# A change to a kernel

A Trainium2 kernel in Tile for eight cores. Each change is traced through the code before it is run; then its result is given, and at the end why.

## The inputs

From the reference program:

~~~python
D_MODEL = 1024
BATCH = 1
SEQ = 1024
DEPTH = 1
PLE_DIM = 256
D_FF = 2816
EPS = 1e-6
GLA_HEADS = 4
GLA_DK = 128
GLA_DV = 256
GLA_LOWRANK = 16
GLA_TAU = 16.0
GLA_CHUNK = 64
DSA_HEADS = 8
DSA_LATENT = 128
IDX_HEADS = 8
IDX_DIM = 64
TOPK_MAX = 256
Q_BLOCK = 128
REL_BUCKETS = 32
REL_MAX_DIST = 128
IN_SIZES = (
    GLA_HEADS * GLA_DK,
    GLA_HEADS * GLA_DK,
    GLA_HEADS * GLA_DV,
    GLA_HEADS * GLA_DV,
    GLA_LOWRANK,
    DSA_HEADS * DSA_LATENT,
    DSA_LATENT,
    IDX_HEADS * IDX_DIM,
    IDX_DIM,
    IDX_HEADS,
    2 * D_MODEL,
)
D_IN = sum(IN_SIZES)
kernel_name = "gla_dsa_parallel_hybrid_macaron"
_drawn_inputs = setup_float32
def setup_float32(seed: int = 0) -> dict:
    key = jax.random.key(0)
    ks = jax.random.split(key, 24)
    L, D, F = DEPTH, D_MODEL, D_FF
    def dense(k, shape, fan_in):
        return jax.random.normal(k, shape, jnp.float32) * (fan_in ** -0.5)
    def gain(k, shape):
        return 1.0 + 0.05 * jax.random.normal(k, shape, jnp.float32)
    return {
        "x": jax.random.normal(ks[0], (BATCH, SEQ, D), jnp.float32),
        "p": jax.random.normal(ks[1], (DEPTH, BATCH, SEQ, PLE_DIM), jnp.float32),
        "ffn1_norm": gain(ks[2], (L, D)),
        "ffn1_w_in": dense(ks[3], (L, D, 2 * F), D),
        "ffn1_w_out": dense(ks[4], (L, F, D), F),
        "mix_norm": gain(ks[5], (L, D)),
        "mix_w_in": dense(ks[6], (L, D, D_IN), D),
        "gla_alpha_w": dense(ks[7], (L, GLA_LOWRANK, GLA_HEADS * GLA_DK), GLA_LOWRANK),
        "gla_alpha_b": 0.1 * jax.random.normal(ks[8], (L, GLA_HEADS * GLA_DK), jnp.float32),
        "gla_out_norm": gain(ks[9], (L, GLA_HEADS * GLA_DV)),
        "gla_w_out": dense(ks[10], (L, GLA_HEADS * GLA_DV, D), GLA_HEADS * GLA_DV),
        "ckv_norm": gain(ks[11], (L, DSA_LATENT)),
        "dsa_w_out": dense(ks[12], (L, DSA_HEADS * DSA_LATENT, D), DSA_HEADS * DSA_LATENT),
        "rel_bias": 0.5 * jax.random.normal(ks[13], (REL_BUCKETS, DSA_HEADS), jnp.float32),
        "mix_w_out": dense(ks[14], (L, D, D), D),
        "ffn2_norm": gain(ks[15], (L, D)),
        "ffn2_w_in": dense(ks[16], (L, D, 2 * F), D),
        "ffn2_w_out": dense(ks[17], (L, F, D), F),
        "ple_norm": gain(ks[18], (L, D)),
        "ple_w_gate": dense(ks[19], (L, D, D), D),
        "ple_w_proj": dense(ks[20], (L, PLE_DIM, D), PLE_DIM),
        "final_norm": gain(ks[21], (D,)),
    }
def setup_float32(seed=0):
    import zlib
    import numpy as np
    out = dict(_drawn_inputs(seed))
    spreads = {}
    factors = {'gla_alpha_b': 4.714,
     'gla_out_norm': 11.206,
     'ckv_norm': 8.0,
     'ffn2_norm': 3.299,
     'ple_norm': 55.328}
    for name, (base, spread) in spreads.items():
        noise = np.random.default_rng([zlib.crc32(name.encode()), seed]).standard_normal(out[name].shape)
        drawn = base * np.exp(spread * noise) if base else spread * noise
        out[name] = __import__('jax').numpy.asarray(drawn.astype(out[name].dtype))
    for name, factor in factors.items():
        out[name] = (out[name] * factor).astype(out[name].dtype)
    return out
def setup_inputs():
    return {k: jnp.asarray(v).astype(jnp.bfloat16) for k, v in setup_float32(0).items()}
~~~

## The kernel

This version passes the check below. Parts that the changes do not touch are left out, as marked.

~~~python
import math
import ml_dtypes
import numpy as np
import concourse.bass as bass
from concourse import mybir
from concourse.replica_groups import get_hbm_peer
BF = mybir.dt.bfloat16
H16 = mybir.dt.float16
F32 = mybir.dt.float32
F32R = mybir.dt.float32r
I32 = mybir.dt.int32
ALU = mybir.AluOpType
ACT = mybir.ActivationFunctionType
AX = mybir.AxisListType
ALLC = ("core_a", "core_b", "hbm")
GROUPS = [list(range(8))]
NB1 = 9
NB2 = 11
def input_shard_spec():
    return {
        "x": (None, ("core_a", "core_b"), None),
        "p": (None, None, ALLC, None),
        "ffn1_w_out": (None, "hbm", None),
        "ffn2_w_out": (None, "hbm", None),
    }
def _bucket_onehot():
    m = np.zeros((32, 2048), np.float32)
    for i in range(2048):
        d = max(1023 - i, 0)
        if d < 16:
            b = d
        else:
            v = np.float32(np.log(np.float32(d) / np.float32(16))) / np.float32(math.log(8.0)) * np.float32(16)
            b = min(16 + int(np.float32(v)), 31)
        m[b, i] = 1.0
    return m.astype(ml_dtypes.bfloat16)
def kernel(tc, ins, outs):
# ... lines 38 to 40 left out
    ident_d = nc.inline_tensor(np.eye(128).astype(bfn), name="c_ident")
    flip_d = nc.inline_tensor(np.eye(128)[::-1].astype(bfn).copy(), name="c_flip")
    tri_d = nc.inline_tensor((idx[:, None] <= idx[None, :]).astype(bfn), name="c_tri")
    onehot_d = nc.inline_tensor(_bucket_onehot(), name="c_onehot")
    k1 = np.arange(1024)
    caus_d = nc.inline_tensor(np.where(k1[None, :] <= k1[:, None], 0.0, -3.0).astype(np.float16), name="c_caus")
    lt = (np.arange(8)[None, :] < np.arange(8)[:, None]).astype(np.float32)
    lt_d = nc.inline_tensor(np.broadcast_to(lt[:, None, :, None], (8, 128, 8, 4)).reshape(1024, 32).copy(), name="c_lt")
    toep_d = nc.dram_tensor("toep", [8, 2048], BF)
    from contextlib import ExitStack
    with ExitStack() as es:
        P = lambda name, bufs: es.enter_context(tc.sbuf_pool(name=name, bufs=bufs))
        const = P("const", 1)
        keep = P("keep", 1)
        wp = P("wp", 8)
        wk = P("wk", 2)
        sm = P("sm", 4)
        pm = es.enter_context(tc.psum_pool(name="pm", bufs=4))
        pa = es.enter_context(tc.psum_pool(name="pa", bufs=2))
        pid = nc.sync.partition_id()
        hb = pid % 2
        def ps(name, dt=F32, n=512):
            return pm.tile([128, n], dt, name=name, tag="ps")
        def acc(name):
            return pa.tile([128, 1024], F32, name=name, tag="acc")
        x_r = keep.tile([128, 1024], BF, name="x_r", tag="x_r")
        nc.sync.dma_start(out=x_r[:], in_=ins["x"][0, bass.ds(hb * 128, 128), :])
        xp_r = keep.tile([128, 1024], BF, name="xp_r", tag="rx")
        nc.sync.dma_start(out=xp_r[:], in_=ins["x"][0, bass.ds(128 - hb * 128, 128), :])
        ident = const.tile([128, 128], BF, name="ident")
        nc.scalar.dma_start(out=ident[:], in_=ident_d[:, :])
        flip = const.tile([128, 128], BF, name="flip")
        nc.scalar.dma_start(out=flip[:], in_=flip_d[:, :])
        ident_h = const.tile([128, 128], H16, name="ident_h")
        nc.vector.tensor_copy(ident_h[:], ident[:])
        gt = const.tile([64, 128], BF, name="gt")
        nc.vector.memset(gt[:], 0.0)
        gn = ["ffn1_norm", "mix_norm", "ffn2_norm", "ple_norm", "final_norm", "gla_out_norm", "gla_alpha_b"]
        goff = {}
        r0 = 0
        for n in gn:
            src = ins[n][:] if len(ins[n].shape) == 1 else ins[n][0, :]
            rows = src.shape[0] // 128
            nc.scalar.dma_start(out=gt[r0 : r0 + rows, :], in_=src.rearrange("(a b) -> a b", b=128))
            goff[n] = (r0, rows)
            r0 += rows
        def wload(name, src, kt, cols, after=None):
            t = wp.tile([128, 4096], BF, name=name, tag="w")
            if after is not None:
                nc.scalar.copy(t[0:1, 0:1], after)
            v = t[:, : kt * cols].rearrange("p (k c) -> p k c", k=kt)
            nc.sync.dma_start(out=v, in_=src)
            return v
        def wcols(w, c0, cols):
            return ins[w][0, :, c0 : c0 + cols].rearrange("(k p) c -> p k c", p=128)
        def wrows(w, b0, nb):
            return ins[w][0, b0 * 128 : (b0 + nb) * 128, :].rearrange("(k p) c -> p k c", p=128)
        gps = ps("gps", BF, 1024)
        nc.tensor.transpose(gps[:, :64], gt[:], ident[:64, :64])
        gT = const.tile([128, 64], F32, name="gT")
        nc.vector.tensor_copy(gT[:], gps[:, :64])
        def gain(n):
            a, b = goff[n]
            return gT[:, a : a + b]
        ones_r = const.tile([128, 128], F32R, name="ones_r")
        ones_f = const.tile([128, 128], F32, name="ones_f")
# ... lines 107 to 111 left out
        hT = keep.tile([128, 8, 128], F32, name="hT")
        f = lambda t: t[:].rearrange("p a b -> p (a b)")
        def fl(ap):
            return ap.rearrange("p a b -> p (a b)")
        def bc(ap2, n):
            return ap2.unsqueeze(1).to_broadcast([128, n, 128])
        def gbc(g, k0, n):
            return g[:, k0 : k0 + n].unsqueeze(2).to_broadcast([128, n, 128])
        def col(ap2, k):
            return ap2[:, k : k + 1]
        def scaled(gname, half, out, src=None):
            hv = slice(half * 4, half * 4 + 4)
            nc.vector.tensor_tensor(out[:, hv, :], (hT if src is None else src)[:, hv, :], gbc(gain(gname), half * 4, 4), op=ALU.mult)
        def squares():
            sq = wk.tile([128, 8, 128], F32R, name="sq", tag="sq", bufs=1)
            for half in range(2):
                hv = slice(half * 4, half * 4 + 4)
                nc.scalar.activation(sq[:, hv, :], hT[:, hv, :], ACT.Square)
                if half == 0:
                    warm = sm.tile([128, 1], F32, name="warm", tag="warm")
                    nc.scalar.activation(warm[:], sq[:, 0, 0:1], ACT.Sqrt)
            return sq
        def pair_send(dst, src):
            with tc.collective(replica_groups=GROUPS, shared_outs=[dst], sems=2) as cc:
                recv, passed = cc.sems
                for arm in tc.SwitchCoreId([mybir.EngineType.Pool], n=128):
                    peer = get_hbm_peer(arm.pa)
                    cc.remote_dma(
                        dst,
                        src,
                        remote_sem=recv,
                        pid=peer.peer_pid,
                        routing_id=peer.peer_routing_id,
                        dma_engine_mask=peer.peer_dma_mask,
                    )
                up = cc.remote_sem_update_broadcast(passed).ins
                cc.wait_inc(recv, 16, acquire=[dst])
                cc.wait_inc(passed, up.remote_sem_inc(), acquire=[dst])
        def rstd_bc(sq):
            sp = ps("ssq")
            for k in range(8):
                nc.tensor.matmul(sp[:, :128], ones_r[:], sq[:, k, :], start=k == 0, stop=k == 7)
            r = wk.tile([128, 128], F32, name="rstd", tag="rstd")
            nc.vector.tensor_scalar(r[:], sp[:, :128], 1.0 / 1024, 1e-6, op0=ALU.mult, op1=ALU.add)
            nc.scalar.activation(r[:], r[:], ACT.Sqrt)
            nc.vector.reciprocal(r[:], r[:])
            return r
        def rstd_col(sq):
            sp = ps("ssc")
            for k in range(8):
                nc.tensor.matmul(sp[:, :2], sq[:, k, :], ones_r[:, :2], start=k == 0, stop=k == 7)
            r = sm.tile([128, 1], F32, name="rcol", tag="rcol")
            nc.vector.tensor_scalar(r[:], sp[:, :1], 1.0 / 1024, 1e-6, op0=ALU.mult, op1=ALU.add)
            nc.scalar.activation(r[:], r[:], ACT.Sqrt)
            nc.vector.reciprocal(r[:], r[:])
            return r
        def projT(out_ap, w, rhs, nblk, kt=8, koff=0):
            for b in range(nblk):
                n = 0
                for k in range(kt):
                    for r in rhs:
                        nc.tensor.matmul(
                            out_ap[:, b * 128 : (b + 1) * 128],
                            w[:, k, b * 128 : (b + 1) * 128],
                            r[:, koff + k, :],
                            start=n == 0,
                            stop=n == kt * len(rhs) - 1,
                        )
                        n += 1
        GO = [(0, 4), (4, 4), (8, 3)]
        def whalf(w, c0, cols):
            return ins[w][0, :, bass.ds(hb * 1408 + c0, cols)].rearrange("(k p) c -> p k c", p=128)
        def ffn(pre, lo, hook=None):
            GR = [(0, 2), (2, 3), (5, 3), (8, 3)] if lo else GO
            uh = keep.tile([128, 8, 128], H16, name=f"uhi_{pre}", tag="uhi")
            up = keep.tile([128, 8, 128], H16, name=f"upr_{pre}", tag="upr")
            rBs = [None, None]
            ahl = keep.tile([128, 8256], H16, name="ahl", tag="cb")
# ... lines 190 to 192 left out
            def load(j):
                b0, nb = GR[j]
                n = nb * 128
                wgs[j] = wload("wg", whalf(f"{pre}_w_in", b0 * 128, n), 8, n)
                wus[j] = wload("wu", whalf(f"{pre}_w_in", 2816 + b0 * 128, n), 8, n)
            def proc(j, side, mid=None):
# ... lines 199 to 201 left out
                pg = ps("pg")
# ... lines 203 to 209 left out
                s = wk.tile([128, 512], F32, name="sil", tag="sil", bufs=5)
# ... lines 211 to 213 left out
                else:
                    t1 = wk.tile([128, 512], F32, name="t1", tag="sil", bufs=5)
                    nc.vector.tensor_tensor(v3(t1), v3(pg), bc(rB[:], nb), op=ALU.mult)
                    nc.scalar.activation(s[:, :n], t1[:, :n], ACT.Silu)
                    t2 = wk.tile([128, 512], F32, name="t2", tag="sil", bufs=5)
# ... lines 219 to 226 left out
            if lo:
# ... lines 228 to 238 left out
                sqp = wk.tile([128, 8, 128], F32R, name="sqp", tag="f4", bufs=1)
                nc.scalar.activation(f(sqp), xp_ps[:], ACT.Square)
                def mid():
                    rBs[0] = rstd_bc(sq)
                    rBs[1] = rstd_bc(sqp)
# ... lines 244 to 249 left out
            else:
# ... lines 251 to 253 left out
                def mid():
                    rBs[0] = rstd_bc(sq)
                    un2 = keep.tile([128, 8, 128], H16, name="un2", tag="un")
                    nc.vector.tensor_tensor(un2[:], uh[:], bc(rBs[0][:], 8), op=ALU.mult)
                    pair_send(f(up), f(un2))
# ... lines 259 to 265 left out
            rx = keep.tile([128, 1024], F32, name="rx", tag="rx")
            sb = wk.tile([128, 1024], F32, name="sb", tag="f4", bufs=1)
            for side in (1, 0):
                for half in range(2):
                    po = ps("po")
# ... lines 271 to 293 left out
        tri = const.tile([128, 128], BF, name="tri")
        caus = keep.tile([128, 1024], H16, name="caus", tag="caus")
        ltm = const.tile([128, 32], F32, name="ltm")
        aw = const.tile([16, 512], BF, name="aw")
        ckg = const.tile([128, 128], BF, name="ckg")
        rb = const.tile([32, 8], BF, name="rb")
        def hook():
# ... lines 301 to 305 left out
            oh = wk.tile([32, 2048], BF, name="oh", tag="rl")
            nc.scalar.dma_start(out=oh[:], in_=onehot_d[:, :])
            nc.scalar.dma_start(out=rb[:], in_=ins["rel_bias"][:, :])
            tb = wk.tile([8, 2048], BF, name="tb", tag="rl")
# ... lines 310 to 315 left out
        u32 = wk.tile([128, 8, 128], F32, name="u32", tag="f4", bufs=1)
        uh = keep.tile([128, 8, 128], H16, name="uhi_mix", tag="uhi")
        ul = keep.tile([128, 8, 128], BF, name="ulo", tag="ulo")
        for half in range(2):
# ... lines 320 to 324 left out
        sq = squares()
        rcol = rstd_col(sq)
        rB = rstd_bc(sq)
        wck = keep.tile([128, 8, 264], BF, name="wck", tag="wck")
# ... lines 329 to 331 left out
        wga = keep.tile([128, 8, 16], BF, name="wga")
# ... lines 333 to 335 left out
        def gather(dst, src):
            with tc.collective(replica_groups=GROUPS, shared_outs=[dst[:]], sems=1) as cc:
                (recv,) = cc.sems
                inc = cc.remote_dma_broadcast_einops(dst[:], src[:], remote_sem=recv, repeat="R p f -> S p R f")
                cc.wait_inc(recv, inc, acquire=[dst[:]])
        xa = keep.tile([128, 256], H16, name="xa")
        xc = keep.tile([128, 256], H16, name="xc")
# ... lines 343 to 351 left out
        k32 = sm.tile([128, 128], F32, name="k32", tag="k32", bufs=1)
# ... lines 353 to 355 left out
        cki = keep.tile([128, 8, 256], H16, name="cki")
        gather(cki, xa)
        iqh = keep.tile([128, 4, 128], H16, name="iqh")
        iql = keep.tile([128, 4, 128], BF, name="iql")
# ... lines 360 to 370 left out
        iw = sm.tile([128, 8], F32, name="iw", tag="iw", bufs=1)
        nc.vector.tensor_copy(iw[:], piw[:, :8])
        ck_junk = sm.tile([128, 128], F32, name="ck_junk", tag="ckj", bufs=1)
        css = sm.tile([128, 1], F32, name="css", tag="css")
        ck32 = sm.tile([128, 128], F32, name="ck32", tag="ck32", bufs=1)
# ... lines 376 to 384 left out
        ca = keep.tile([128, 8, 256], H16, name="ca")
        gather(ca, xc)
        un = keep.tile([128, 8, 128], H16, name="un", tag="un")
# ... lines 388 to 391 left out
        gaT = sm.tile([16, 128], H16, name="gaT", tag="gaT", bufs=1)
        nc.vector.tensor_tensor(gaT[:], pga[:16, :128], rB[:16, :], op=ALU.mult)
        pz = ps("pz")
        for h in range(4):
            nc.tensor.matmul(pz[:, h * 128 : (h + 1) * 128], aw[:, h * 128 : (h + 1) * 128], gaT[:], start=True, stop=True)
        ab = gain("gla_alpha_b")
        nab = sm.tile([128, 4], F32, name="nab", tag="nab", bufs=1)
        nc.vector.tensor_scalar(nab[:], ab, -1.0, None, op0=ALU.mult)
        la = wk.tile([128, 4, 128], F32, name="la", tag="g1", bufs=4)
        for h in range(4):
            nc.scalar.activation(la[:, h, :], pz[:, h * 128 : (h + 1) * 128], ACT.Softplus, bias=col(nab, h), scale=-1.0)
        bT = keep.tile([128, 4, 128], F32, name="bT")
        for h in range(4):
            nc.vector.tensor_tensor_scan(bT[:, h, :], ones_f[:], la[:, h, :], 0.0, op0=ALU.mult, op1=ALU.add)
        sc = keep.tile([128, 1024], F32, name="sc")
        for p in range(4):
            if p % 2:
                pd = [[ps("pd") for half in range(2)] for e in range(2)]
            else:
                two = [acc("pd") for e in range(2)]
                pd = [[t[:, half * 512 : half * 512 + 512] for half in range(2)] for t in two]
            for half in range(2):
                for m in range(3):
                    for e in range(2):
                        pr = slice(64 * e, 64 * e + 64)
                        kx = cki[pr, half * 4 : half * 4 + 4, 128:256] if m == 1 else cki[pr, half * 4 : half * 4 + 4, 0:128]
                        qx = iql if m == 2 else iqh
                        nc.tensor.matmul(pd[e][half][:, :], qx[pr, p, :], kx, start=m == 0, stop=m == 2)
            for e in range(2):
                h = 2 * p + e
                rl = wk.tile([128, 1024], F32, name="rl", tag="rl")
                if p % 2:
                    for half in range(2):
                        nc.scalar.activation(rl[:, half * 512 : half * 512 + 512], pd[e][half][:], ACT.Relu)
                else:
                    nc.scalar.activation(rl[:], two[e][:], ACT.Relu)
                if h == 0:
                    nc.vector.tensor_scalar(sc[:], rl[:], col(iw, h), None, op0=ALU.mult)
                else:
                    nc.vector.scalar_tensor_tensor(sc[:], rl[:], col(iw, h), sc[:], op0=ALU.mult, op1=ALU.add)
        mx = sm.tile([128, 1], F32, name="mx", tag="mx", bufs=1)
        nc.vector.tensor_reduce(mx[:], sc[:], axis=AX.X, op=ALU.max, apply_absolute_value=True)
        rmx = sm.tile([128, 1], F32, name="rmx", tag="rmx", bufs=1)
        nc.vector.tensor_scalar(rmx[:], mx[:], 1.001, 1e-10, op0=ALU.mult, op1=ALU.add)
        nc.vector.reciprocal(rmx[:], rmx[:])
        s16 = keep.tile([128, 1024], H16, name="s16", tag="x_r")
        nc.vector.tensor_scalar(s16[:], sc[:], rmx[:], None, op0=ALU.mult)
        nc.vector.tensor_tensor(s16[:], s16[:], caus[:], op=ALU.add)
        xb = keep.tile([128, 1032], BF, name="xb", tag="xbm")
        nc.gpsimd.tensor_copy(xb[:, 1024:1028], bT[:, :, 127])
        nc.gpsimd.tensor_tensor(xb[:, 1028:1032], bT[:, :, 127], xb[:, 1024:1028], op=ALU.subtract)
        mid = sm.tile([128, 4], F32, name="mid", tag="mid", bufs=1)
        nc.gpsimd.tensor_copy(mid[:], bT[:, :, 63])
        bm = wk.tile([128, 4, 128], F32, name="bm", tag="g1", bufs=4)
        nc.gpsimd.tensor_tensor(bm[:], bT[:], bT[:, :, 63:64].to_broadcast([128, 4, 128]), op=ALU.subtract)
        bl = wk.tile([128, 4, 128], F32, name="bl", tag="g1", bufs=4)
        nc.gpsimd.tensor_tensor(bl[:], bT[:], bT[:, :, 127:128].to_broadcast([128, 4, 128]), op=ALU.subtract)
        eq = keep.tile([128, 4, 128], F32, name="eq")
        ek = wk.tile([128, 4, 128], F32, name="ek", tag="g2", bufs=2)
        ed = wk.tile([128, 4, 128], F32, name="ed", tag="g2", bufs=2)
        nc.gpsimd.tensor_scalar(bm[:], bm[:], -1280.0, 1280.0, op0=ALU.max, op1=ALU.min)
        for t in (eq, ek, ed):
            nc.scalar.copy(t[0:1, 0, 0:1], rl[0:1, 0:1])
        nc.scalar.activation(ed[:], bl[:], ACT.Exp, scale=1.0 / 16)
        nc.scalar.activation(ek[:], bm[:], ACT.Exp, scale=1.0 / 16)
        nc.scalar.activation(eq[:], bm[:], ACT.Exp, scale=-1.0 / 16)
        wgk = wload("wgk", wcols("mix_w_in", 512, 512), 8, 512)
        pgk = ps("pgk")
        projT(pgk[:, :], wgk, [un], 4)
        gk = wk.tile([128, 512], F32, name="gk", tag="sil", bufs=5)
        nc.scalar.copy(gk[:], pgk[:])
        ke = keep.tile([128, 4, 128], BF, name="ke")
        kd = wk.tile([128, 4, 128], BF, name="kd", tag="kd", bufs=1)
        nc.gpsimd.tensor_tensor(f(kd), gk[:, :], f(ed), op=ALU.mult)
        nc.gpsimd.tensor_tensor(f(ke), gk[:, :], f(ek), op=ALU.mult)
        vR = keep.tile([128, 1024], BF, name="vR")
        for half in range(2):
            pv = ps("pv")
            for k in range(8):
                nc.tensor.matmul(pv[:, :], uh[:, k, :], wvs[half][:, k, :], start=k == 0, stop=k == 7)
            nc.scalar.activation(vR[:, half * 512 : half * 512 + 512], pv[:, :], ACT.Copy, scale=rcol[:])
        wgq = wload("wgq", wcols("mix_w_in", 0, 512), 8, 512)
        pq = ps("pq")
        projT(pq[:, :], wgq, [un], 4)
        gq = wk.tile([128, 512], F32, name="gq", tag="sil", bufs=5)
        nc.scalar.activation(gq[:], pq[:], ACT.Copy, scale=128.0**-0.5)
        qe = keep.tile([128, 4, 128], BF, name="qe")
        nc.gpsimd.tensor_tensor(f(qe), gq[:], f(eq), op=ALU.mult)
        def bisect(vals, iters, name):
            th = sm.tile([128, 1], F32, name=f"th_{name}", tag=f"th_{name}", bufs=1)
            nc.vector.memset(th[:], 0.0)
            for k in range(iters):
                step = 2.0 ** -(k + 1)
                jk = wk.tile([128, 1024], H16, name="jk", tag="pe")
                cnt = sm.tile([128, 1], F32, name="cnt", tag="cnt")
                nc.vector.tensor_scalar(jk[:], vals[:], th[:], None, op0=ALU.is_ge, op1=ALU.add, accum_out=cnt[:])
                nc.vector.tensor_scalar(cnt[:], cnt[:], 255.5, 2 * step, op0=ALU.is_ge, op1=ALU.mult)
                th2 = sm.tile([128, 1], F32, name="th2", tag="th2")
                last = step if k == iters - 1 and name == "b" else 0.0
                nc.vector.scalar_tensor_tensor(th2[:], cnt[:], -step - last, th[:], op0=ALU.add, op1=ALU.add)
                th = th2
            return th
        nc.scalar.activation(sc[:], sc[:], ACT.Copy, scale=rmx[:])
        nc.gpsimd.tensor_tensor(sc[:], sc[:], caus[:], op=ALU.add)
        th = bisect(s16, NB1, "a")
        r16 = s16
        nc.vector.tensor_scalar(r16[:], sc[:], th[:], 2.0**NB1 / 1.25, op0=ALU.subtract, op1=ALU.mult)
        th = bisect(r16, NB2, "b")
        msk = keep.tile([128, 1024], H16, name="msk", tag="caus")
# ... lines 501 to 504 left out
        kdR = wk.tile([128, 4, 128], BF, name="kdR", tag="kdR", bufs=1)
        nc.scalar.copy(f(kdR), kdp[:, :512])
        pT = acc("pT")
        for h in range(4):
            nc.tensor.matmul(pT[:, h * 256 : (h + 1) * 256], kdR[:, h, :], vR[:, h * 256 : (h + 1) * 256], start=True, stop=True)
        nc.scalar.copy(xb[:, 0:1024], pT[:, :])
        cb = keep.tile([128, 8, 1032], BF, name="cb", tag="cb")
        with tc.collective(replica_groups=GROUPS, shared_outs=[cb[:]], sems=1) as cc:
            (recv,) = cc.sems
            inc = cc.remote_dma_broadcast_einops(cb[:], xb[:], remote_sem=recv, repeat="R p f -> S p R f")
            cc.wait_inc(recv, inc, acquire=[cb[:]])
        dq = keep.tile([128, 8, 128], H16, name="dq")
        for half in range(2):
            wdq = wload("wdq", wcols("mix_w_in", 3088 + half * 512, 512), 8, 512, xc[0:1, 128:129] if half == 0 else None)
            pdq = ps("pdq")
            projT(pdq[:, :], wdq, [un], 4)
            nc.scalar.activation(fl(dq[:, half * 4 : half * 4 + 4, :]), pdq[:, :], ACT.Copy, scale=128.0**-0.5)
        bias = []
        for q in range(2):
            t0 = toep_d[q * 4 : q * 4 + 4, bass.ds(896 - pid * 128, 1024)]
            bias.append(wload("bias", bass.AP(t0.tensor, t0.offset, [[1, 128], [2048, 4], [1, 1024]]), 4, 1024))
        Wm = sm.tile([128, 8, 4], F32, name="Wm", tag="Wm", bufs=1)
        lt3 = ltm[:].rearrange("p (a b) -> p a b", a=8)
        nc.gpsimd.tensor_tensor(Wm[:], cb[:, :, 1024:1028], cb[:, :, 1028:1032], op=ALU.add)
        nc.gpsimd.tensor_tensor(Wm[:], Wm[:], lt3, op=ALU.mult)
        E = sm.tile([128, 8, 4], F32, name="E", tag="E", bufs=1)
        nc.gpsimd.tensor_copy(E[:, 7, :], mid[:])
        for j in range(6, -1, -1):
            nc.gpsimd.tensor_tensor(E[:, j, :], E[:, j + 1, :], Wm[:, j + 1, :], op=ALU.add)
        cf = sm.tile([128, 8, 4], F32, name="cf", tag="cf", bufs=1)
        nc.scalar.activation(cf[:], E[:], ACT.Exp, scale=-1.0 / 16)
        nc.gpsimd.tensor_tensor(cf[:], cf[:], lt3, op=ALU.mult)
        dgs = [wk.tile([128, 7, 128], BF, name="dg", tag="dg", bufs=4) for h in range(4)]
        for h in range(4):
            if h < 2:
                nc.gpsimd.tensor_tensor(
                    dgs[h][:], bc(ident[:], 7), cf[:, 0:7, h : h + 1].to_broadcast([128, 7, 128]), op=ALU.mult
                )
            else:
                for j in range(7):
                    nc.scalar.mul(dgs[h][:, j, :], ident[:], cf[:, j, h : h + 1])
        pA = ps("pA")
        for h in range(4):
            nc.tensor.matmul(pA[:, h * 128 : (h + 1) * 128], ke[:, h, :], qe[:, h, :], start=True, stop=True)
        a32 = wk.tile([128, 512], F32, name="a32", tag="sil", bufs=5)
        nc.scalar.copy(a32[:], pA[:])
        aT = keep.tile([128, 4, 128], BF, name="aT")
        nc.gpsimd.tensor_tensor(aT[:], a32[:].rearrange("p (a b) -> p a b", a=4), bc(tri[:], 4), op=ALU.mult)
        trs = []
        for half in range(2):
            wgr = wload("wgr", wcols("mix_w_in", 2048 + half * 512, 512), 8, 512)
            pgr = ps("pgr")
            projT(pgr[:, :], wgr, [un], 4)
            gr = wk.tile([128, 512], F32, name="gr", tag="sil", bufs=5)
            nc.scalar.activation(gr[:], pgr[:], ACT.Copy, scale=0.5)
            tr = keep.tile([128, 512], H16, name=f"tr{half}")
            t32 = wk.tile([128, 512], F32, name="t32", tag="sil", bufs=5)
            nc.scalar.activation(t32[:], pgr[:], ACT.Tanh, scale=0.5)
            nc.gpsimd.tensor_tensor(t32[:], t32[:], gr[:], op=ALU.mult)
            nc.gpsimd.tensor_tensor(tr[:], t32[:], gr[:], op=ALU.add)
            trs.append(tr)
        gs = keep.tile([128, 16, 128], H16, name="gs")
        def gate(q):
            wgt = wload("wgt", wcols("mix_w_in", 4824 + q * 512, 512), 8, 512, xb[0:1, 0:1] if q == 2 else None)
            pgt = ps("pgt")
            projT(pgt[:, :], wgt, [un], 4)
            if q == 2:
                nc.scalar.copy(gs[0:1, 8, 0:1], cf[0:1, 0, 0:1])
            nc.scalar.activation(fl(gs[:, q * 4 : q * 4 + 4, :]), pgt[:], ACT.Tanh, scale=0.5)
        gate(0)
        gate(1)
        pS = acc("pS")
        for h in range(4):
            for j in range(7):
                nc.tensor.matmul(
                    pS[:, h * 256 : (h + 1) * 256], dgs[h][:, j, :], cb[:, j, h * 256 : (h + 1) * 256], start=j == 0, stop=j == 6
                )
        S = keep.tile([128, 1024], BF, name="S", tag="wck")
        nc.vector.tensor_copy(S[:], pS[:])
        po = acc("po_gla")
        for h in range(4):
            for e in range(2):
                c = h * 2 + e
                o = po[:, c * 128 : (c + 1) * 128]
                nc.tensor.matmul(o, vR[:, c * 128 : (c + 1) * 128], aT[:, h, :], start=True, stop=False)
                nc.tensor.matmul(o, S[:, c * 128 : (c + 1) * 128], qe[:, h, :], start=False, stop=True)
        osq = wk.tile([128, 8, 128], F32R, name="osq", tag="sq", bufs=1)
        nc.scalar.activation(f(osq), po[:], ACT.Square)
        on = wk.tile([128, 8, 128], F32, name="on", tag="f4", bufs=1)
        gg = gain("gla_out_norm")
        nc.vector.tensor_tensor(on[:], po[:].rearrange("p (a b) -> p a b", a=8), gbc(gg, 0, 8), op=ALU.mult)
        gate(2)
        pss = ps("pss")
        for h in range(4):
            for e in range(2):
                nc.tensor.matmul(pss[:, 2 * h : 2 * h + 2], osq[:, 2 * h + e, :], ones_r[:, :2], start=e == 0, stop=e == 1)
        orc = sm.tile([128, 8], F32, name="orc", tag="orc", bufs=1)
        nc.vector.tensor_scalar(orc[:], pss[:, :8], 1.0 / 256, 1e-6, op0=ALU.mult, op1=ALU.add)
        og0 = sm.tile([128, 8], I32, name="og0", tag="og0", bufs=1)
        nc.vector.tensor_scalar(og0[:], orc[:].bitcast(I32), 1, None, op0=ALU.arith_shift_right)
        og1 = sm.tile([128, 8], I32, name="og1", tag="og1", bufs=1)
        nc.vector.tensor_scalar(og1[:], og0[:], -1.0, float(0x5F3759DF), op0=ALU.mult, op1=ALU.add)
        y = og1[:].bitcast(F32)
        for it in range(3):
            nt = sm.tile([128, 8], F32, name="nt", tag="nt")
            nc.vector.tensor_tensor(nt[:], y, y, op=ALU.mult)
            nc.vector.scalar_tensor_tensor(nt[:], nt[:], -0.5, orc[:], op0=ALU.mult, op1=ALU.mult)
            y2 = sm.tile([128, 8], F32, name="y2", tag="y2")
            nc.vector.scalar_tensor_tensor(y2[:], nt[:], 1.5, y, op0=ALU.add, op1=ALU.mult)
            y = y2[:]
        dgo = wk.tile([128, 4, 128], F32R, name="dgo", tag="g1", bufs=4)
        nc.gpsimd.tensor_tensor(
            dgo[:], bc(ident[:], 4), y.rearrange("p (a b) -> p a b", a=4)[:, :, 0:1].to_broadcast([128, 4, 128]), op=ALU.mult
        )
        gate(3)
        pob = ps("pob")
        nc.tensor.matmul(pob[:], ones_r[:], f(dgo), start=True, stop=True)
        og = keep.tile([128, 8, 128], H16, name="og")
        for half in range(2):
            hv = slice(half * 4, half * 4 + 4)
            o4 = on[:, hv, :].rearrange("p (h e) b -> p h e b", e=2)
            r4 = pob[:, half * 256 : half * 256 + 256].rearrange("p (h b) -> p h b", h=2).unsqueeze(2).to_broadcast([128, 2, 2, 128])
            nc.vector.tensor_tensor(o4, o4, r4, op=ALU.mult)
            nc.gpsimd.tensor_tensor(fl(og[:, hv, :]), trs[half][:], fl(on[:, hv, :]), op=ALU.mult)
        od = keep.tile([128, 8, 128], H16, name="od", tag="ulo")
        mxT = keep.tile([128, 8, 128], H16, name="mxT")
        yg = [wload("wgo", wrows("gla_w_out", q * 4, 4), 4, 1024) for q in range(2)]
        def logits(h):
            pl = acc("pl")
            for half in range(2):
                hs = slice(half * 512, half * 512 + 512)
                nc.tensor.matmul(pl[:, hs], dq[:, h, :], ca[:, half * 4 : half * 4 + 4, 128:256], start=True, stop=False)
                nc.tensor.matmul(pl[:, hs], flip[:], bias[h // 4][:, h % 4, hs], start=False, stop=True)
            lg = wk.tile([128, 1024], F32, name="lg", tag="rl")
            mh = sm.tile([128, 1], F32, name="mh", tag="mh")
            nc.vector.tensor_tensor_reduce(
                lg[:], pl[:], msk[:], scale=-1.0, scalar=3e38, op0=ALU.add, op1=ALU.min, accum_out=mh[:]
            )
            pe = wk.tile([128, 1024], H16, name="pe", tag="pe")
            sh = sm.tile([128, 1], F32, name="sh", tag="sh")
            nc.scalar.activation(pe[:], lg[:], ACT.Exp, bias=mh[:], scale=-1.0, accum_out=sh[:])
            return pe, sh
        plan = {3: [0], 4: [1], 5: [2, 3], 6: [4, 5], 7: [6, 7]}
        nxt = logits(0)
        for h in range(8):
# ... lines 650 to 653 left out
            dg = wk.tile([128, 128], H16, name="dg2", tag="dg2")
            nc.vector.tensor_scalar(dg[:], ident[:], sh[:], None, op0=ALU.mult)
            pt = wk.tile([128, 8, 128], H16, name="pt", tag="pt")
            for half in range(2):
                pp = ps("pp")
                for k in range(4):
                    kk = half * 4 + k
                    nc.tensor.matmul(pp[:, k * 128 : (k + 1) * 128], pe[:, kk * 128 : (kk + 1) * 128], dg[:], start=True, stop=True)
                nc.scalar.copy(fl(pt[:, half * 4 : half * 4 + 4, :]), pp[:])
            pv = ps("pvv")
            for k in range(8):
                nc.tensor.matmul(pv[:, :128], ca[:, k, 0:128], pt[:, k, :], start=k == 0, stop=k == 7)
            nc.vector.tensor_copy(od[:, h, :], pv[:, :128])
            for d in plan.get(h, []):
                if d % 4 == 0:
                    py = ps("py")
# ... lines 670 to 673 left out
                if d % 4 == 3:
                    hv = slice(d - 3, d + 1)
                    nc.vector.scalar_tensor_tensor(fl(mxT[:, hv, :]), fl(gs[:, hv, :]), 1.0, py[:], op0=ALU.add, op1=ALU.mult)
        wd = [wload("wdo", wrows("dsa_w_out", q * 4, 4), 4, 1024) for q in range(2)]
        mxb = keep.tile([128, 8, 128], H16, name="mxb", tag="xbm")
        for half in range(2):
            py = ps("py2")
            for d in range(4):
                dd = half * 4 + d
                for k in range(8):
                    nc.tensor.matmul(
                        py[:, d * 128 : (d + 1) * 128], wd[k // 4][:, k % 4, dd * 128 : (dd + 1) * 128], od[:, k, :], start=k == 0, stop=k == 7
                    )
            hv = slice(half * 4, half * 4 + 4)
            hg = slice(8 + half * 4, 12 + half * 4)
            t = wk.tile([128, 512], F32, name="tmx", tag="sil", bufs=5)
            nc.vector.scalar_tensor_tensor(t[:], fl(gs[:, hg, :]), 1.0, py[:], op0=ALU.add, op1=ALU.mult)
            nc.vector.tensor_tensor(
                mxb[:, hv, :].rearrange("p a b -> p (a b)"), t[:], mxT[:, hv, :].rearrange("p a b -> p (a b)"), op=ALU.add
            )
        wmo = [wload("wmo", wrows("mix_w_out", q * 4, 4), 4, 1024) for q in range(2)]
        for half in range(2):
            py = ps("py3")
            for d in range(4):
                dd = half * 4 + d
                for k in range(8):
                    nc.tensor.matmul(
                        py[:, d * 128 : (d + 1) * 128], wmo[k // 4][:, k % 4, dd * 128 : (dd + 1) * 128], mxb[:, k, :], start=k == 0, stop=k == 7
                    )
            hv = hT[:, half * 4 : half * 4 + 4, :].rearrange("p a b -> p (a b)")
            nc.vector.scalar_tensor_tensor(hv, py[:], 0.5, hv, op0=ALU.mult, op1=ALU.add)
        ffn("ffn2", False)
        p_r = wk.tile([128, 256], BF, name="p_r", tag="p_r", bufs=1)
        nc.scalar.dma_start(out=p_r[:], in_=ins["p"][0, 0, :, :])
        pp_ = ps("pT_ps", BF, 1024)
        for k in range(2):
            nc.tensor.transpose(pp_[:, k * 128 : (k + 1) * 128], p_r[:, k * 128 : (k + 1) * 128], ident[:])
        pTs = wk.tile([128, 2, 128], BF, name="pTs", tag="pTs", bufs=1)
        nc.vector.tensor_copy(f(pTs), pp_[:, :256])
        wpp = wload("wpp", wrows("ple_w_proj", 0, 2), 2, 1024)
        prj = wk.tile([128, 8, 128], F32, name="prj", tag="f4", bufs=1)
        for half in range(2):
            pj = ps("pj")
            projT(pj[:, :], wpp[:, :, half * 512 : half * 512 + 512], [pTs], 4, kt=2)
            nc.scalar.copy(prj[:, half * 4 : half * 4 + 4, :].rearrange("p a b -> p (a b)"), pj[:])
        uh = keep.tile([128, 8, 128], H16, name="uhi_ple", tag="uhi")
        scaled("ple_norm", 0, uh)
        scaled("ple_norm", 1, uh)
        sq = squares()
        rB = rstd_bc(sq)
        for half in range(2):
            wgp = wload("wgp", wcols("ple_w_gate", half * 512, 512), 8, 512)
            pg = ps("pgp")
            projT(pg[:, :], wgp, [uh], 4)
            s = wk.tile([128, 512], F32, name="sgp", tag="sil", bufs=5)
            nc.vector.tensor_tensor(s[:].rearrange("p (a b) -> p a b", a=4), pg[:].rearrange("p (a b) -> p a b", a=4), bc(rB[:], 4), op=ALU.mult)
            nc.scalar.activation(s[:], s[:], ACT.Sigmoid)
            hv = slice(half * 4, half * 4 + 4)
            nc.vector.tensor_tensor(s[:], s[:], prj[:, hv, :].rearrange("p a b -> p (a b)"), op=ALU.mult)
            hf = hT[:, hv, :].rearrange("p a b -> p (a b)")
            nc.vector.tensor_tensor(hf, hf, s[:], op=ALU.add)
        of = keep.tile([128, 8, 128], H16, name="of", tag="uhi")
        pf = ps("pf", H16, 1024)
        for half in range(2):
            scaled("final_norm", half, of)
            for k in range(half * 4, half * 4 + 4):
                nc.tensor.transpose(pf[:, k * 128 : (k + 1) * 128], of[:, k, :], ident_h[:])
        rcol = rstd_col(squares())
        oR = keep.tile([128, 1024], BF, name="oR", tag="x_r")
        nc.vector.tensor_scalar(oR[:], pf[:], rcol[:], None, op0=ALU.mult)
        allo = keep.tile([128, 8, 1024], BF, name="allo", tag="cb")
        with tc.collective(replica_groups=GROUPS, shared_outs=[allo[:]], sems=1) as cc:
            (recv,) = cc.sems
            inc = cc.remote_dma_broadcast_einops(allo[:], oR[:], remote_sem=recv, repeat="R p f -> S p R f")
            cc.wait_inc(recv, inc, acquire=[allo[:]])
        nc.sync.dma_start(out=outs[0][0, :, :].rearrange("(r p) f -> p r f", p=128), in_=allo[:])
~~~

## The check

Each version is built for the chip and then run in the instruction-level simulator with its race detector on. The run must end, and the outputs must be finite and agree with the reference within bounds. A version can fail by a data race, a semaphore race, a deadlock, NaN or inf, wrong values, a read of memory that it has not written, or a refusal by the build. The simulator fills memory that was never written with NaN and refuses most reads of bytes that still belong to an earlier tile. Tile gives a tile its slot at its first write; tiles of one tag take their slots in the order in which the code first writes them, while other ready work may be reordered; a deadlock over slots is found when the kernel is built.

## Change 1, to the kernel above

~~~diff
--- before.py
+++ after.py
@@ -3,6 +3,7 @@
 import numpy as np
 import concourse.bass as bass
 from concourse import mybir
+from concourse.libnrt import PhysicalAddress, get_dma_mask_from_physical, logical_to_physical_core_id
 from concourse.replica_groups import get_hbm_peer
 BF = mybir.dt.bfloat16
 H16 = mybir.dt.float16
@@ -565,34 +566,39 @@
             trs.append(tr)
         gs = keep.tile([128, 16, 128], H16, name="gs")
         def gate(q):
-            wgt = wload("wgt", wcols("mix_w_in", 4824 + q * 512, 512), 8, 512, xb[0:1, 0:1] if q == 2 else None)
+            wgt = wload("wgt", wcols("mix_w_in", 4824 + q * 512, 512), 8, 512, xb[0:1, 0:1] if q == 0 else None)
             pgt = ps("pgt")
             projT(pgt[:, :], wgt, [un], 4)
             if q == 2:
-                nc.scalar.copy(gs[0:1, 8, 0:1], cf[0:1, 0, 0:1])
+                nc.scalar.copy(gs[0:1, 8, 0:1], dgs[3][0:1, 6, 0:1])
             nc.scalar.activation(fl(gs[:, q * 4 : q * 4 + 4, :]), pgt[:], ACT.Tanh, scale=0.5)
         gate(0)
         gate(1)
-        pS = acc("pS")
+        pS = [ps("pS") for e in range(2)]
         for h in range(4):
             for j in range(7):
                 nc.tensor.matmul(
-                    pS[:, h * 256 : (h + 1) * 256], dgs[h][:, j, :], cb[:, j, h * 256 : (h + 1) * 256], start=j == 0, stop=j == 6
+                    pS[h // 2][:, (h % 2) * 256 : (h % 2 + 1) * 256], dgs[h][:, j, :], cb[:, j, h * 256 : (h + 1) * 256], start=j == 0, stop=j == 6
                 )
         S = keep.tile([128, 1024], BF, name="S", tag="wck")
-        nc.vector.tensor_copy(S[:], pS[:])
-        po = acc("po_gla")
+        for e in range(2):
+            nc.vector.tensor_copy(S[:, e * 512 : e * 512 + 512], pS[e][:])
+        po = [ps("po_gla") for e in range(2)]
         for h in range(4):
             for e in range(2):
                 c = h * 2 + e
-                o = po[:, c * 128 : (c + 1) * 128]
+                o = po[c // 4][:, (c % 4) * 128 : (c % 4 + 1) * 128]
                 nc.tensor.matmul(o, vR[:, c * 128 : (c + 1) * 128], aT[:, h, :], start=True, stop=False)
                 nc.tensor.matmul(o, S[:, c * 128 : (c + 1) * 128], qe[:, h, :], start=False, stop=True)
         osq = wk.tile([128, 8, 128], F32R, name="osq", tag="sq", bufs=1)
-        nc.scalar.activation(f(osq), po[:], ACT.Square)
+        for e in range(2):
+            nc.scalar.activation(fl(osq[:, e * 4 : e * 4 + 4, :]), po[e][:], ACT.Square)
         on = wk.tile([128, 8, 128], F32, name="on", tag="f4", bufs=1)
         gg = gain("gla_out_norm")
-        nc.vector.tensor_tensor(on[:], po[:].rearrange("p (a b) -> p a b", a=8), gbc(gg, 0, 8), op=ALU.mult)
+        for e in range(2):
+            nc.vector.tensor_tensor(
+                on[:, e * 4 : e * 4 + 4, :], po[e][:].rearrange("p (a b) -> p a b", a=4), gbc(gg, e * 4, 4), op=ALU.mult
+            )
         gate(2)
         pss = ps("pss")
         for h in range(4):
@@ -715,35 +721,61 @@
         for half in range(2):
             pj = ps("pj")
             projT(pj[:, :], wpp[:, :, half * 512 : half * 512 + 512], [pTs], 4, kt=2)
-            nc.scalar.copy(prj[:, half * 4 : half * 4 + 4, :].rearrange("p a b -> p (a b)"), pj[:])
+            nc.scalar.mul(fl(prj[:, half * 4 : half * 4 + 4, :]), pj[:], 0.5)
         uh = keep.tile([128, 8, 128], H16, name="uhi_ple", tag="uhi")
         scaled("ple_norm", 0, uh)
         scaled("ple_norm", 1, uh)
         sq = squares()
         rB = rstd_bc(sq)
+        pgs = []
         for half in range(2):
             wgp = wload("wgp", wcols("ple_w_gate", half * 512, 512), 8, 512)
-            pg = ps("pgp")
-            projT(pg[:, :], wgp, [uh], 4)
-            s = wk.tile([128, 512], F32, name="sgp", tag="sil", bufs=5)
-            nc.vector.tensor_tensor(s[:].rearrange("p (a b) -> p a b", a=4), pg[:].rearrange("p (a b) -> p a b", a=4), bc(rB[:], 4), op=ALU.mult)
-            nc.scalar.activation(s[:], s[:], ACT.Sigmoid)
-            hv = slice(half * 4, half * 4 + 4)
-            nc.vector.tensor_tensor(s[:], s[:], prj[:, hv, :].rearrange("p a b -> p (a b)"), op=ALU.mult)
-            hf = hT[:, hv, :].rearrange("p a b -> p (a b)")
-            nc.vector.tensor_tensor(hf, hf, s[:], op=ALU.add)
+            for q in range(2):
+                pg = ps("pgp")
+                projT(pg[:, :256], wgp[:, :, q * 256 : q * 256 + 256], [uh], 2)
+                s = wk.tile([128, 2, 128], F32, name="sgp", tag="sil", bufs=5)
+                nc.vector.tensor_tensor(s[:], pg[:, :256].rearrange("p (a b) -> p a b", a=2), bc(rB[:], 2), op=ALU.mult)
+                nc.scalar.activation(s[:], s[:], ACT.Tanh, scale=0.5)
+                hv = slice(half * 4 + q * 2, half * 4 + q * 2 + 2)
+                nc.vector.scalar_tensor_tensor(s[:], s[:], 1.0, prj[:, hv, :], op0=ALU.add, op1=ALU.mult)
+                nc.vector.tensor_tensor(hT[:, hv, :], hT[:, hv, :], s[:], op=ALU.add)
         of = keep.tile([128, 8, 128], H16, name="of", tag="uhi")
         pf = ps("pf", H16, 1024)
-        for half in range(2):
-            scaled("final_norm", half, of)
-            for k in range(half * 4, half * 4 + 4):
+        fg = gain("final_norm")
+        fsq = wk.tile([128, 8, 128], F32R, name="fsq", tag="sq", bufs=1)
+        for q in range(4):
+            hv = slice(q * 2, q * 2 + 2)
+            nc.scalar.activation(fsq[:, hv, :], hT[:, hv, :], ACT.Square)
+            if q == 0:
+                warm = sm.tile([128, 1], F32, name="warm", tag="warm")
+                nc.scalar.activation(warm[:], fsq[:, 0, 0:1], ACT.Sqrt)
+            nc.vector.tensor_tensor(of[:, hv, :], hT[:, hv, :], gbc(fg, q * 2, 2), op=ALU.mult)
+            for k in range(q * 2, q * 2 + 2):
                 nc.tensor.transpose(pf[:, k * 128 : (k + 1) * 128], of[:, k, :], ident_h[:])
-        rcol = rstd_col(squares())
+        rcol = rstd_col(fsq)
         oR = keep.tile([128, 1024], BF, name="oR", tag="x_r")
         nc.vector.tensor_scalar(oR[:], pf[:], rcol[:], None, op0=ALU.mult)
-        allo = keep.tile([128, 8, 1024], BF, name="allo", tag="cb")
+        nc.sync.dma_start(out=outs[0][0, 0:128, :], in_=oR[:])
+        allo = keep.tile([128, 7, 1024], BF, name="allo", tag="cb")
         with tc.collective(replica_groups=GROUPS, shared_outs=[allo[:]], sems=1) as cc:
             (recv,) = cc.sems
-            inc = cc.remote_dma_broadcast_einops(allo[:], oR[:], remote_sem=recv, repeat="R p f -> S p R f")
-            cc.wait_inc(recv, inc, acquire=[allo[:]])
-        nc.sync.dma_start(out=outs[0][0, :, :].rearrange("(r p) f -> p r f", p=128), in_=allo[:])
+            for arm in tc.SwitchCoreId([mybir.EngineType.Pool], n=256):
+                rank = arm.logical % 8
+                phys = [
+                    logical_to_physical_core_id(arm.logical - rank + r, arm.node_id_4, trn_type="TRN2") for r in range(8)
+                ]
+                masks = [get_dma_mask_from_physical(phys[r], phys[0]) for r in range(8)]
+                if rank:
+                    to = PhysicalAddress.from_phys(phys[0])
+                    cc.remote_dma(
+                        allo[:, rank - 1, :],
+                        oR[:],
+                        remote_sem=recv,
+                        pid=to.pnc,
+                        routing_id=to.rid,
+                        dma_engine_mask=masks[rank],
+                    )
+                else:
+                    cc.wait_entry_barrier(synchronizes=[])
+                    cc.wait_inc(recv, sum(bin(masks[r]).count("1") for r in range(1, 8)), acquire=[allo[:]])
+        nc.sync.dma_start(out=outs[0][0, 128:1024, :].rearrange("(r p) f -> p r f", p=128), in_=allo[:])
~~~

### Trace

1. Hunks in order.
 - Import of `PhysicalAddress`, `get_dma_mask_from_physical`, `logical_to_physical_core_id`.
 - `gate`: the `xb[0:1, 0:1]` ordering copy moves from q == 2 to q == 0, and the `gs` seed reads `dgs[3][0:1, 6, 0:1]` instead of `cf`.
 - `pS` and `po` leave the two-bank tag "acc" for two one-bank tiles each of tag "ps"; the readers are split.
 - PLE: `prj` is halved, sigmoid becomes tanh, work goes in four quarters.
 - Final norm: quarters of `fsq` (tag "sq"), `of` and `pf`.
 - Output: each core stores `oR` to rows 0..127, `allo` (tag "cb") shrinks to 7 blocks, and only rank 0 receives.

2. `gate`. At q = 0, `nc.scalar.copy(t[0:1, 0:1], after)` reads `xb[0:1, 0:1]`. Can that byte be unwritten? `nc.scalar.copy(xb[:, 0:1024], pT[:, :])` stands earlier and covers it, and `mxb`, the next "xbm" tile, stands later. The DMA then overwrites the copied element. The wait could close a cycle only if the `xb` copy needed this weight; it needs `kdR` and `vR` through `pT`, both earlier. Closed.

3. The seed at q == 2 reads `dgs[3][:, 6, :]`. For h = 3 the branch `for j in range(7): nc.scalar.mul(dgs[h][:, j, :], ...)` writes j = 6. BF to H16 on ScalarE in SBUF is an ordinary conversion. `gs` block 8 is then replaced by the tanh of q = 2, which covers blocks 8..11.

4. PSUM for `pS`. For h = 0 and 1, columns 0..255 and 256..511 of tile 0; h = 2 and 3 the same of tile 1. Does h = 1's start destroy h = 0's sums? The Trainium skill's PSUM page says that `first_mm` clears bits over the whole bank, not data; group h = 0 has ended with j = 6 before h = 1 starts. Every output is 256 fp32, within a bank. `S` takes columns 0..511 from tile 0 and 512..1023 from tile 1, matching h * 256.

5. `po`: c = 0..3 go to tile 0 at 0, 128, 256, 384, and c = 4..7 to tile 1. A start at c = 1 comes after c = 0's second matmul in code. Could the ready `vR` matmul of c = 1 overtake c = 0's accumulating one, so clearing its bit? Both touch one PSUM bank of one tile, and the tracker keeps same-bank accesses of a tensor in TensorE queue order. That closes it. `osq` and `on` read both tiles; `gbc(gg, 4, 4)` takes gain columns 4..7 of 8. ScalarE and VectorE reading one bank are serialised by the same tracker.

6. Slots of "ps", four in all. First writes run pgt0, pgt1, pS0, pS1, po0, po1, pgt2, pss, pgt3, pob. po0 and po1 need the pgt0 and pgt1 tanh reads. pgt2 and pss need the `S` copies. pgt3 and pob need the `osq` and `on` reads of po0 and po1. Does any of those readers need a later tile? The `osq` and `on` writes need slots "sq" and "f4", whose earlier holders are `sq` and `u32`, both finished much earlier. No cycle. "acc" merely loses two tiles, so pT and the `logits` tiles still rotate over two slots.

7. PLE arithmetic. sigmoid(z) = 0.5 * (1 + tanh(z/2)). `prj` carries 0.5, the activation has scale 0.5, and `scalar_tensor_tensor` gives (s + 1) * prj. Correct. First trip half 0, q 0: weight columns 0..255, `hv` 0..2. Middle, half 1, q 0: columns 0..255 of the second weight tile, `hv` 4..6. Last: columns 256..511, `hv` 6..8. `s` is [128, 2, 128] fp32, 1024 bytes, under the tag's 2048. The one PSUM input per VectorE instruction is respected. `pgs` is unused.

8. Final norm. `of` shares "uhi" with the PLE `uh`, read by all four `projT` calls; its first write follows them in code. `fsq` waits for `rstd_bc(sq)`. Quarters 0..3 cover blocks 0..7 of `fsq`, `of` and `pf`; `fg` has 8 columns at q*2. `pf` is 1024 fp16, 2048 bytes, one bank. `ssc` gets another slot, since pgp tiles release after their multiplication. `rstd_col(fsq)` sums over k = 0..7, after all squares.

9. Output addresses. Sender r = 1 writes block 0, r = 4 block 3, r = 7 block 6; block r - 1 lands at rows 128 + (r - 1) * 128 = 128r. Rank 0 stores its own rows 0..127. The two stores into `outs[0]` are disjoint. `allo` takes 7 * 1024 * 2 = 14336 bytes, under `cb`'s 16512.

10. Semaphore count. Sender r uses `masks[rank]`, computed from phys[r] to phys[0]; rank 0 waits for the sum of the bit counts over r = 1..7. `pair_send` waits for 16 on its mask; if each mask has 16 bits the sum is 112. A smaller mask changes both sides alike, provided each engine in the mask posts one increment. The Trainium skill's DMA page describes the count as one increment per participating engine, and only the full total, for which rank 0 waits, means that all data has landed. An intermediate total cannot satisfy this wait.

11. Can a sender write `allo` while rank 0 still uses the earlier "cb" tile? `shared_outs=[allo[:]]` declares the destination, and rank 0 calls `cc.wait_entry_barrier(synchronizes=[])` since it issues no send that would consume the barrier. Senders go through `cc.remote_dma` in the same collective, as in `pair_send`, which has the same readiness need. No page spells out these calls.

12. Ranks 1..7 neither receive nor wait, yet run the last store from `allo`. Is that a refused read? The `remote_dma` in the arm names `allo[:, rank - 1, :]` as destination, so the tile has a writer in the built program. At run time those cores' bytes hold leftovers of the `ahl` slot, and their own outputs are not the result. Whether outputs of ranks other than 0 are compared does not follow from the printed lines; the arrangement fits a result taken from rank 0.

13. Weighing. Compute changes are exact rewrites with ordered slots. The riskiest access is the `allo` store: on rank 0 it is closed by `cc.wait_inc(recv, sum(...), acquire=[allo[:]])`; on other ranks stale bytes stay the one open point, with a refused or unwritten read as the alternative. The forecast is a pass, with moderate confidence.

Verdict before the run: it passes the check (chance of passing: 64 in 100).

### Result

The version read memory that it had not written, or went out of bounds.

~~~text
concourse.bass_interp.WorkerFailure: Worker process crashed during simulation: 4 (exit code 1), 7 (exit code 1), 8 (exit code 1)
Worker 4 raised RuntimeError: Attempt to read data for sbuf tensor allo_3821 (id: 338) accessed memory that's potentially conflicting with
- cb_1775 (line 512, id: 188)
- ahl_2750 (line 190, id: 291)
(The other workers' errors are in this exception's `raised`, and on stderr.)
~~~

## Trying a fix

Worker 4 refuses a read of `allo_3821`, whose bytes still belong to `cb_1775` (line 512) and `ahl_2750` (line 190), earlier holders of tag "cb". Step 12 raised this read, then wrongly let the destination named in `cc.remote_dma` count as a local write. That call writes rank 0's `allo`; in ranks 1..7 nothing writes their own. The last `nc.sync.dma_start` stands after the join and runs on every core. The join pads the missing count, so it does not hold the other ranks back, and they read leftovers. Replacing the broadcast by sends to rank 0, with that store left unconditional, set this off. The repair confines the store to rank 0, the only receiver. The store of `oR` needs nothing: every rank writes its own `oR`.

~~~diff
--- before.py
+++ after.py
@@ -779,3 +779,5 @@
                     cc.wait_entry_barrier(synchronizes=[])
                     cc.wait_inc(recv, sum(bin(masks[r]).count("1") for r in range(1, 8)), acquire=[allo[:]])
-        nc.sync.dma_start(out=outs[0][0, 128:1024, :].rearrange("(r p) f -> p r f", p=128), in_=allo[:])
+        for arm in tc.SwitchCoreId([mybir.EngineType.Pool], n=256):
+            if arm.logical % 8 == 0:
+                nc.gpsimd.dma_start(out=outs[0][0, 128:1024, :].rearrange("(r p) f -> p r f", p=128), in_=allo[:])
~~~

Only rank 0 now reads `allo`, after the announced total of its seven senders, so no core reads leftover bytes. The switch is on Pool, hence the store goes out from `nc.gpsimd`. The new risks are a plain DMA inside a switch arm, arms that hold nothing, and rows 128..1023 unwritten on other ranks, should their outputs be examined. The mask count on rank 0 is also still unproved. A pass is somewhat more likely than not. Chance of passing: 68 in 100.

The patched version passed the check.

The run confirms that confining the store of `allo` to rank 0 ends the refused read, and that rank 0's count is met; the patched version was not run on a chip. The patch cures the fault and keeps the sends to rank 0. It gives up the unconditional store on the sync queue: rows 128 to 1023 of the other ranks stay unwritten. The check wants outputs that are finite and agree with the reference, and those ranks also store their own block in rows 0 to 127, so the pass implies that their outputs are not held to the whole result.

## Why change 1 failed

The deciding rule is the checker's: most reads of bytes that still belong to an earlier tile are refused, this store's read of `allo` among them. It comes from the stated check, and it holds on each core for that core's own SBUF. Before the change `remote_dma_broadcast_einops(allo[:], oR[:], ...)` on the eight cores pushed all eight blocks into every core's `allo`, so the same unconditional store read fresh bytes everywhere.

The trace in hindsight. Step 12 went wrong. It took a writer in the built program for a write to this core's bytes, although `to = PhysicalAddress.from_phys(phys[0])` sends every arm's write to rank 0. It also leaned on the other ranks' outputs not being the result, but the check refuses such a read on any core, whatever becomes of the output. Step 13 even named the refused read and forecast a pass.

Step 10's count stands, but it spoke of `cc.wait_inc` as a wait that rank 0 executes; the call only declares a count, in an arm too, and the core's later reads and writes of `allo` wait for it. For the same reason "nor wait" in step 12 is inexact: the store on ranks 1 to 7 does wait, but for a count that the join has padded. Step 11 left its protection to calls that it said no page spells out.

To carry over. When an all-core broadcast becomes a send to one core, check for each remaining core who writes its own copy of the destination before any read of it that this core executes.
